# A change to a kernel

A Trainium2 kernel in raw Bass. Each change is traced through the code before it is run; then its result is given, and at the end why.

## The inputs

From the reference program:

~~~python
D_MODEL = 1024
BATCH = 1
SEQ = 1024
DEPTH = 2
N_MIXERS = 3
POOL_WINDOWS = (2, 4, 8, 16)
POOL_GROUPS = len(POOL_WINDOWS)
POOL_GROUP_DIM = D_MODEL // POOL_GROUPS
SGU_CHUNK = 128
SGU_WIDTH = D_MODEL
SGU_HEAD_DIM = 128
SGU_HEADS = SGU_WIDTH // SGU_HEAD_DIM
MLA_HEADS = 16
MLA_Q_LORA = 256
MLA_KV_LORA = 128
MLA_NOPE = 128
MLA_ROPE = 64
MLA_V = 128
ROPE_THETA = 10000.0
Q_BLOCK = 128
D_FF = 4 * D_MODEL
RMS_EPS = 1e-6
LN_EPS = 1e-5
MAX_POS_OFFSET = 4096
N_POOL_LAYERS = len(range(0, DEPTH, N_MIXERS))
N_SGU_LAYERS = len(range(1, DEPTH, N_MIXERS))
N_MLA_LAYERS = len(range(2, DEPTH, N_MIXERS))
DEPTH_2 = 1
GRID_W = 64
HEAD_DIM = 64
D_MIX = D_MODEL
A_HEADS = 8
A_KV_HEADS = 2
B_HEADS = 8
A_WIDTH = A_HEADS * HEAD_DIM
A_KV_WIDTH = A_KV_HEADS * HEAD_DIM
B_WIDTH = B_HEADS * HEAD_DIM
SPLITS = (A_WIDTH, A_KV_WIDTH, A_KV_WIDTH, A_WIDTH, B_WIDTH, B_WIDTH, B_WIDTH, B_WIDTH)
D_IN = sum(SPLITS)
AXIS_DIM = HEAD_DIM // 2
ROPE_PAIRS = AXIS_DIM // 2
def setup_inputs(seed=0):
    out = dict(first_inputs(seed))
    for name, value in second_inputs(seed + 1).items():
        if name != "x":
            out[name + "_2"] = value
    return out
def setup_inputs(seed=0):
    import zlib
    import numpy as np
    out = dict(_drawn_inputs(seed))
    spreads = {}
    factors = {'sgu_ln_g': 4.222,
     'sgu_ln_b': 8.0,
     'sgu_b_s': 2.808,
     'norm_gain_2': 8.0,
     'q_norm_a_2': 8.0,
     'k_norm_a_2': 8.0,
     'na_rpb_2': 35.89,
     'final_norm_gain_2': 7.776}
    for name, (base, spread) in spreads.items():
        noise = np.random.default_rng([zlib.crc32(name.encode()), seed]).standard_normal(out[name].shape)
        drawn = base * np.exp(spread * noise) if base else spread * noise
        out[name] = __import__('jax').numpy.asarray(drawn.astype(out[name].dtype))
    for name, factor in factors.items():
        out[name] = (out[name] * factor).astype(out[name].dtype)
    return out
~~~

## The kernel

This version passes the check below. Parts that the changes do not touch are left out, as marked.

~~~python
import concourse.bass as bass
import numpy as np
from concourse import mybir
F32 = mybir.dt.float32
F32R = mybir.dt.float32r
ALU = mybir.AluOpType
ACT = mybir.ActivationFunctionType
AX_X = mybir.AxisListType.X
P = 128
S = 1024
D = 1024
KT = D // P
NH = 2
H = S // NH
F = 4 * D
UC = 256
UNIT = KT * UC
CHUNKS = F // UC
FT = UC // P
MODS = 6 * KT
# ... lines 21 to 50 left out
STEPS = ("start opening prepare ahead split weights_lo ada mods norm pool up down values normalise_v spatial gates mix "
         "resplit spill project scale_x rotation heads v_a silu plain vals attend_start attend attend_end "
         "finish").split()
class Tally:
    def __init__(self):
        self.n = dict.fromkeys("u w c uc un a d t h b q s st n sp ada mod x g o ol r v v2 vg".split(), 0)
        self.reg, self.per = None, {}
        self.lead = 0
        self.stored = [0] * SLOTS
    def __call__(self, name, more=0):
        v = self.n[name] + more
        return self.reg * self.per[name] + v if self.reg is not None and self.per.get(name) else v
# ... lines 63 to 67 left out
    def masked(self, e):
        v = (self.n["v"] // PAIR - 4) * 4 + 2 * e + 2
        return self.reg * 4 + v if self.reg is not None else v
    def loads(self, n, first=0, ahead=0):
        v = (self.n["v"] // PAIR + 1 + ahead - first) * n
        return self.reg * (self.per["v"] // PAIR * n) + v if self.reg is not None else v
    def fill(self):
        v = self.n["u"] // STAGES + 1
        return self.reg * (self.per["u"] // STAGES) + v if self.reg is not None else v
    def loop(self, eng, count, per, body):
        start = dict(self.n)
        with eng.Fori(0, count) as i:
            self.reg, self.per = i, per
            body(i)
            self.reg = None
        for name in self.n:
            assert name == "uc" or self.n[name] == start[name] + per.get(name, 0), name
            self.n[name] = start[name] + count * per.get(name, 0)
# ... lines 86 to 88 left out
def build(nc, x_in, cols_in, const_in, ada_w, pool_w, sgu_in, sgu_ws, sgu_bs, sgu_out, w1, w2,
          rope_in, mask_in, w_in2, rpb, w_out2, out):
    top = [(nc.sbuf_base + 31) // 32 * 32]
    def sb(name, shape, dt=F32, at=None):
        size = 4 * int(np.prod(shape[1:]))
        where = top[0] if at is None else at
        if at is None:
# ... lines 96 to 104 left out
    mod = sb("mod", [P, 2, MODS])
# ... lines 106 to 210 left out
    def tile(order, i):
        return (i // KT, i % KT) if order == "down" else (i % 4 // 2, 2 * (i // 4) + i % 2)
    def sums(order, hf):
        return SUM if order == "down" or hf == 0 else SUM2
# ... lines 215 to 220 left out
    def complete(order, hf):
        return KT * (hf + 1) if order == "down" else 14 + 2 * hf
    def pooled_tile(n):
        return KT - 2 - n // 2 * 2 + n % 2
    def mod_columns(cc):
        return Dn[:, 0, cc * KT:cc * KT + KT] if cc < 2 else A[:, 0, cc * KT:cc * KT + KT]
    def row_bank(cc, h):
        return PS_ALL[0:1, (2, 4, 0)[cc] + h, :]
# ... lines 229 to 237 left out
    d_ready, d_free = sem("d_ready"), sem("d_free")
# ... lines 239 to 253 left out
    ada_half, ada_sum, mod_done = sem("ada_half"), sem("ada_sum"), sem("mod_done")
# ... lines 255 to 279 left out
    def src_in(w, c):
        return w.rearrange("(k p) n -> p k n", p=P)[:, :, bass.ds(c * UC, UC)]
    def src_values(c, kh):
        return sgu_in.rearrange("(k p) n -> p k n", p=P)[:, 4 * kh:4 * kh + 4, D + c * H:D + (c + 1) * H]
    def src_w2(l, c):
        return w2[l].rearrange("(q p) n -> p q n", p=P)[:, bass.ds(c * FT, FT), :]
    def src_ada(l, cc, q):
        return ada_w[l].rearrange("(k p) n -> p k n", p=P)[:, 2 * q:2 * q + 2, bass.ds(cc * D, D)]
# ... lines 288 to 293 left out
    def banks(n):
        tiles = (n + P - 1) // P
        return [(0, 0, tiles // 2), (1, tiles // 2, tiles - tiles // 2)]
    def probs_t(x, u, kind, k, m):
        k += neighbourhood(u % QT)[0] // 2 if kind == "B" else 0
        return x[:, (u // 4) % 2, k:k + m, (u % 4) * P:(u % 4 + 1) * P]
    def key_tiles(kind, g):
        return range(KT) if kind == "A" else range(2 * (g % 2), 2 * (g % 2) + 6)
    def width(kind, u):
        return S if kind == "A" else neighbourhood(u % QT)[1] * GRID
    def nothing(T, *_):
        pass
    def walk(eng, parts):
        do = {**dict.fromkeys(STEPS, nothing), **parts}
        T = Tally()
        def ada(l, cc, q):
            do["ada"](T, l, cc, q)
            T.add(u=1, ada=1)
        def mods(l, cc):
            do["mods"](T, l, cc)
            T.add(mod=1)
        def split(src, kind=None):
            do["split"](T, src)
            if kind != "down":
                do["weights_lo"](T, T.n["u"], T.n["w"], 0, 2)
            T.add(u=1, w=1)
            T.n["uc"], T.n["un"] = T.n["un"], T.n["u"]
        def stores(kind, *args):
            n, dmas = {"heads": lambda what, j, nf: (2 * nf, 2 if what == "q" else 8), "plain": lambda *_: (4, 2),
                       "vals": lambda head, at, n: (QT, 4 if n == P else 2)}[kind](*args)
            for i in range(n):
                T.stored[(T.n["o"] + i) % SLOTS] += dmas
        def step(kind, nxt, counts, *args):
            if nxt is not None:
                split(nxt, kind)
            else:
                T.n["uc"] = T.n["un"]
            do[kind](T, *args)
            if "o" in counts:
                stores(kind, *args)
            T.add(c=1, **counts)
        def norm(which, order="down"):
            do["norm"](T, which, order)
            count_norm(which == 4, order)
            T.add(b=16, h=16, g=1)
        A4 = dict(a=4, t=4, h=4)
        D16 = dict(d=16)
        def count_norm(dual=False, order="down"):
            T.add(q=2 * KT, s=0 if dual else adds(order, 2 * KT - 1),
                  st=2 * KT if dual else 6 if order == "pooled" else 4, n=2)
        do["start"](T)
        do["opening"](T)
        T.add(q=KT)
        do["pool"](T)
        T.add(u=21, ada=8, mod=4, w=2, c=1, b=16, g=1, d=16)
        T.n["un"] = T.n["u"]
        def mlp(l, ada_passes):
            def up(par, nxt, first=False):
                step("up", nxt, A4, par, first)
            def down(par, nxt, ahead=4):
                step("down", nxt, D16, mod[:, l, 5 * KT:6 * KT], par, ahead)
            def passes(first, count, with_ada):
                def body(i):
                    for half_pass in range(2):
                        c = 2 * (i + first) + half_pass
                        if with_ada:
                            ada(1, i, 2 * half_pass)
                            ada(1, i, 2 * half_pass + 1)
                        up(1 - half_pass, src_w2(l, c))
                        down(half_pass, src_in(w1[l], c + 2))
                    if with_ada:
                        mods(1, i)
                per = dict(u=4, uc=4, un=4, w=4, c=4, a=8, d=32, t=8, h=8)
                if with_ada:
                    per.update(u=8, uc=8, un=8, ada=4, mod=1)
                T.loop(eng, count, per, body)
            split(src_in(w1[l], 1))
            if ada_passes:
                for q in range(4):
                    ada(0, 5, q)
# ... lines 374 to 383 stand in the diff
        mlp(0, 6)
        step("down", src_values(0, 0), D16, mod[:, 0, 5 * KT:6 * KT], 1, 0, 2)
        do["spill"](T)
        T.add(sp=1)
        norm(2)
        split(src_values(0, 1))
        do["values"](T, 0, range(1))
        T.add(a=1)
        split(src_values(1, 0))
        do["values"](T, 0, range(1, 8))
        T.add(a=7)
        split(src_values(1, 1))
        do["values"](T, 1, range(5))
        T.add(a=5)
        split(src_in(sgu_in, 0))
        do["values"](T, 1, range(5, 8))
        T.add(a=3, c=4)
        do["spatial"](T)
        def mix(j):
            do["mix"](T, j)
            T.add(d=4)
        do["normalise_v"](T)
        for j in range(4):
            do["prepare"](T, j)
            T.add(h=4)
            step("gates", src_in(sgu_in, j + 1) if j < 3 else src_in(sgu_out, 0), dict(a=4), j)
            mix(j)
        do["resplit"](T)
        T.add(h=2 * KT)
        for j in range(4):
            step("project", src_in(sgu_out, j + 1) if j < 3 else src_in(w1[1], 0), dict(d=4),
                 j, mod[:, 1, 2 * KT:3 * KT], j == 0, 3)
        norm(3, "project")
        do["rotation"](T)
        mlp(1, 0)
        step("down", src_in(w_in2, 0), D16, mod[:, 1, 5 * KT:6 * KT], 1, 0, 4)
        do["spill"](T)
        T.add(sp=1)
        norm(4)
        ahead = [src_in(w_in2, c) for c in range(1, 13)] + [src_in(w_out2, c) for c in range(4)] + [LOADED] * 2
        for T.lead in range(2):
            do["ahead"](T, ahead[T.lead])
        T.lead = 2
        def nxt(j):
            return ahead[j + T.lead]
        for j in range(2):
            step("heads", nxt(j), dict(a=4, o=4, ol=4, r=4), "q", j, FT)
        step("heads", nxt(2), dict(a=2, o=2, ol=2, r=2), "k", 0, 1)
        T.add(c=-1)
        do["v_a"](T)
        T.add(a=2)
        do["vals"](T, 0, P, P)
        stores("vals", 0, P, P)
        T.add(c=1, d=8, o=8, ol=8)
        for j in (3, 4):
            step("silu", nxt(j), dict(a=4), j - 3)
        for j in (5, 6):
            step("plain", nxt(j), dict(d=4, o=4, ol=4), "q", 8 + 4 * (j - 5))
        for j in (7, 8):
            step("plain", nxt(j), dict(d=4, o=4, ol=4), "k", 4 + 4 * (j - 7))
        for j in (9, 10):
            step("vals", nxt(j), dict(d=8, o=8, ol=8), 4 + 4 * (j - 9), 0, UC)
        for j in (11, 12):
            step("silu", nxt(j) if j < 12 else None, dict(a=4), 2 + j - 11)
        do["attend_start"](T)
        for kind in "AB":
            def pair(i, first=False, last=False, kind=kind):
                do["attend"](T, kind, i, ("A" if kind == "B" else None) if first else kind, last)
                T.add(v=PAIR, v2=2 * PAIR, vg=4)
            pair(0, first=True)
            T.loop(eng, 2, dict(v=PAIR, v2=2 * PAIR, vg=4), lambda i: pair(i + 1))
            pair(3, last=True)
        do["attend_end"](T)
        split(nxt(12))
        do["resplit"](T)
        T.add(h=2 * KT)
        for j in range(4):
            step("project", nxt(13 + j) if j < 3 else None, dict(d=4), j, ones[:, 0:KT], j == 0, 5)
        do["scale_x"](T)
        count_norm()
        T.add(x=2 * KT)
# ... lines 465 to 467 left out
    def load_head(eng, T, kind, i, e, what, ahead=0):
# ... lines 469 to 494 left out
    with block:
        @block.sync
        def _(sync):
            def load(T, src):
                if src is LOADED:
# ... lines 500 to 510 left out
            def pool(T):
                for u in range(21):
                    if u == 8:
                        sync.dma_start(PW[:].rearrange("p (a n) -> p a n", a=KT), src_pool).then_inc(pool_w_loaded, 16)
                    src = src_in(w1[0], 0) if u == 20 else src_ada(0, u // 4, u % 4)
# ... lines 516 to 525 left out
            def spatial(T):
                sync.wait_ge(mod_done, T("mod"))
# ... lines 528 to 541 left out
            def store(T, i, n_dma, lo, pairs):
                sync.wait_ge(out_hi, T("o", i + 1))
                if lo is not None:
# ... lines 545 to 590 left out
            def attend(T, kind, i, before, last):
                following = ("B", 0) if last else (kind, i + 1)
                if before is not None:
# ... lines 594 to 612 left out
            def rotation(T):
                sync.wait_ge(d_free, T("d"))
                sync.wait_ge(mod_done, T("mod"))
# ... lines 616 to 623 left out
            walk(sync, dict(start=start, ahead=load, ada=lambda T, l, cc, q: load(T, src_ada(l, cc, q)),
# ... lines 625 to 628 left out
        def _(pool):
# ... lines 630 to 641 left out
            def add_squares(T, order, i):
# ... lines 643 to 650 left out
                else:
                    reach(pool, stat_done, T("st", 2 * hf if order == "down" else 0))
                first = SQ[:, (i - 1) % 2, :] if k == 1 else acc_sum[:]
                nc.gpsimd.tensor_tensor(acc_sum[:], first, SQ[:, i % 2, :], ALU.add).then_inc(sum_done, 1)
            def constant_term():
# ... lines 656 to 661 left out
                pool.wait_ge(mod_done, 1)
                nc.gpsimd.tensor_tensor(shift[:].rearrange("p (g d) -> p g d", d=2),
                                        mod[:, 0, 0:KT].rearrange("p (g d) -> p g d", d=2),
# ... lines 665 to 678 left out
            def down(T, gate, par, ahead, then=None):
                if then not in (None, 4):
                    for i in range(2 * KT):
                        add_squares(T, "down", i)
# ... lines 683 to 759 left out
            walk(pool, dict(start=start, opening=opening, pool=pool_step, down=down,
# ... lines 761 to 763 left out
        def _(act):
# ... lines 765 to 798 left out
            def norm_hi(T, which, n):
                hf, k = n // KT, n % KT
                shift = 0.0 if which == 4 else mod[:, which // 2, (which % 2) * 3 * KT + k:(which % 2) * 3 * KT + k + 1]
                act.wait_ge(tb_ready, T("b", n + 1))
                nc.scalar.activation(Hhi[:, k, half(hf)], NB[:, n % 4, :], ACT.Identity, bias=shift).then_inc(hi_done, 1)
            def completed(T, order, i, at, then):
                act.wait_ge(d_free, at)
                square(T, order, i, then == 4, 6 if then == 1 else 0)
                if order == "down":
# ... lines 808 to 825 left out
            def copy_row(cc):
                act.wait_ge(row_ready, cc + 1)
                act.wait_ge(unit_done, 4 * cc + 4)
                for h in range(2):
                    nc.scalar.activation((rows[0:1, cc, half(h)] if cc < 2 else row2[0:1, 0, half(h)]),
                                         row_bank(cc, h), ACT.Copy).then_inc(row_copied, 1)
# ... lines 832 to 836 left out
            def pool(T):
# ... lines 838 to 847 left out
                act.wait_ge(mod_done, 2)
# ... lines 849 to 856 left out
            def norm(T, which, order):
                if order != "down":
# ... lines 859 to 862 left out
                for n in range(3 if order == "down" else 0, 2 * KT):
                    norm_hi(T, which, n)
            def down(T, gate, par, ahead, then=None):
                if then is not None:
                    for i in range(2 * KT):
                        completed(T, "down", i, T("d", i + 1), then)
            def project(T, j, gate, first, then=None):
                if j == 0 and then is not None:
                    act.wait_ge(set_ready, 6)
                    nc.scalar.activation(root[:], epsc[:, 0:1], ACT.Sqrt)
                if then is not None:
                    for i in range(4):
                        completed(T, "project", 4 * j + i, T("d", i + 1), then)
            def up(T, par, first):
                for hf in range(NH):
                    for f in range(FT):
                        i = hf * FT + f
                        act.wait_ge(a_ready, T("a", i + 1))
                        if first and i == 0:
                            act.wait_ge(lo_done, T("h"))
                        reach(act, ta_ready, T("t", i - 1))
                        nc.scalar.activation(TB[:, i % 2, :], up_bank(i, first), ACT.Relu).then_inc(a_free, 1)
                        act.wait_ge(a_free, T("a", i + 1))
                        act.wait_ge(lo_done, T("h", i - 1))
                        nc.scalar.activation(TA[:, i % 2, :], TB[:, i % 2, :], ACT.Square).then_inc(ta_ready, 1)
                        act.wait_ge(ta_ready, T("t", i + 1))
                        nc.scalar.activation(Mhi[:, par, f, half(hf)], TA[:, i % 2, :], ACT.Copy).then_inc(hi_done, 1)
# ... lines 890 to 971 left out
                    nc.scalar.activation(VF[:, hf, :], A[:, hf, :], ACT.Copy).then_inc(a_free, 1)
            def vals(T, head, at, n):
                for i in range(QT):
                    slot = slot_for(T, i)
                    act.wait_ge(d_ready, T("d", i + 1))
                    nc.scalar.activation(OH[:, slot, 0:n], Dn[:, i % 4, 0:n], ACT.Copy).then_inc(out_hi, 1)
            def silu(T, j):
                for i in range(4):
                    hf, f = i // 2, i % 2
                    act.wait_ge(a_ready, T("a", i + 1))
                    act.wait_ge(out_lo, T.n["r"])
                    nc.scalar.activation(X[:, j * FT + f, half(hf)], A[:, i % 2, :], ACT.Silu).then_inc(a_free, 1)
            def exp(T, u, kind, n):
                act.wait_ge(max_done, T("v", u + 1))
                reach(act, t_ready, T("v2", 2 * u - 2))
                scores = SB_[:, 2 * (u % 2):2 * (u % 2) + 2, :].rearrange("p b n -> p (b n)")[:, 0:n]
                if kind == "B":
                    scores = SC[:, u % 2, 0:n]
                nc.scalar.activation(PE_[:, u % 2, 0:n], scores, ACT.Exp, bias=neg_max[:, u % 4:u % 4 + 1],
                                     accum_out=den[:, u % 4:u % 4 + 1]).then_inc(exp_done, 1)
            def probs_hi(T, u, kind):
                for g, first, m in banks(width(kind, u)):
                    act.wait_ge(t_ready, T("v2", 2 * u + g + 1))
                    if u % 4 == 0:
                        reach(act, o_ready, T("vg", u // 4 - 1))
                    nc.scalar.activation(probs_t(PTh, u, kind, first, m), TP[:, g, 0:m * P]
                                         .rearrange("p (k q) -> p k q", q=P), ACT.Copy).then_inc(th_done, 1)
            def lower_half(T, g):
                act.wait_ge(o_ready, T("vg", g + 1))
                reach(act, os_done, T("vg", g - 1))
                nc.scalar.activation(OT[0:HD, g % 2, :], OB[HD:P, g % 2, :], ACT.Copy).then_inc(ot_done, 1)
            def attend(T, kind, i, before, last):
                for u in range(PAIR):
                    for w, k in lagged(u, 8, kind, before):
                        if w % 4 == 3:
                            lower_half(T, w // 4)
                    for w, k in lagged(u, 3, kind, before):
                        probs_hi(T, w, k)
                    for w, k in lagged(u, 1, kind, before):
                        exp(T, w, k, width(k, w))
            def attend_end(T):
                probs_hi(T, -3, "B")
                exp(T, -1, "B", width("B", -1))
                for u in (-2, -1):
                    probs_hi(T, u, "B")
                lower_half(T, -2)
                lower_half(T, -1)
            walk(act, dict(start=start, prepare=prepare, v_a=v_a, split=split, opening=opening,
                           norm=norm, pool=pool, up=up, down=down, values=values, gates=gates,
                           normalise_v=normalise_v, resplit=resplit, project=project, scale_x=scale_x, heads=heads,
                           vals=vals, silu=silu, plain=plain, attend=attend, attend_end=attend_end))
        @block.vector
        def _(dve):
            own = [0]
            def chained(instruction):
                own[0] += 1
                instruction.then_inc(dve_own, 1)
                dve.wait_ge(dve_own, own[0])
            def start(T):
                dve.wait_ge(c_ready, 1)
            def ada(T, l, cc, q, into=None):
                s = T.n["u"] % STAGES
                total = acc if into is None else into
                if q == 0 and into is None:
                    reach(dve, ada_sum, T("mod"))
                dve.wait_ge(stage_in[s], T.fill() * 16)
                reach(dve, unit_done, T("u"))
                if q == 0:
                    nc.vector.tensor_scalar(out=total[:], in0=stage[:, s, 0:D], scalar1=c_act[:, 0:1], scalar2=None,
                                            op0=ALU.mult).then_inc(ada_half, 1)
                else:
                    nc.vector.scalar_tensor_tensor(out=total[:], in0=stage[:, s, 0:D], scalar=c_act[:, 2 * q:2 * q + 1],
                                                   in1=total[:], op0=ALU.mult, op1=ALU.add).then_inc(ada_half, 1)
                dve.wait_ge(ada_half, T("ada", 1))
                nc.vector.scalar_tensor_tensor(out=total[:], in0=stage[:, s, D:2 * D],
                                               scalar=c_act[:, 2 * q + 1:2 * q + 2], in1=total[:], op0=ALU.mult,
                                               op1=ALU.add).then_inc(unit_done, 1)
            def mods(T, l, cc):
                dve.wait_ge(ada_sum, T("mod", 1))
                b = COLS[f"ada_b{l}"][0]
# ... lines 1052 to 1057 stand in the diff
                at = slice(first * UNIT // 2, after * UNIT // 2)
                ins = nc.vector.tensor_tensor(Wlo[:, w % 2, at], stage[:, u % STAGES, at],
                                              Whi[:, w % 2, at].bitcast(F32), ALU.subtract)
                if after == 2:
                    ins.then_inc(unit_done, 1)
            def make_gain(T, which):
                if which == 4:
                    nc.vector.tensor_scalar(out=g_sq[:, :, 0], in0=col("final_g"), scalar1=0.0, scalar2=1.0,
                                            op0=ALU.mult, op1=ALU.add).then_inc(g_sq_ready, 1)
                    nc.vector.tensor_tensor(g_sq[:, :, 1], col("final_g"), col("final_g"),
                                            ALU.mult).then_inc(g_sq_ready, 1)
                    nc.vector.tensor_tensor(gain[:, 4, :], col("final_g"), col("gain2"), ALU.mult).then_inc(gain_ready, 1)
                    return
                l, sc = which // 2, (which % 2) * 3 * KT + KT
                dve.wait_ge(mod_done, T("mod"))
                nc.vector.scalar_tensor_tensor(out=gain[:, which, :], in0=mod[:, l, sc:sc + KT], scalar=1.0,
                                               in1=col(("mix_g", "mlp_g")[which % 2] + str(l)), op0=ALU.add,
                                               op1=ALU.mult).then_inc(gain_ready, 1)
            def invert(T, hf, dual=False):
                if dual:
                    dve.wait_ge(stat_done, T("st", complete("down", hf)))
                    reach(dve, std_ready, T("n", hf))
                    dve.wait_ge(std1_ready, hf + 1)
                    nc.vector.tensor_scalar(out=both[:], in0=pair_of(hf, 0), scalar1=EPS, scalar2=None,
                                            op0=ALU.mult).then_inc(dve_own, 1)
                    own[0] += 1
                    dve.wait_ge(dve_own, own[0])
                    nc.vector.tensor_tensor(both[:], both[:], pair_of(hf, 1), ALU.add) \
                        .then_inc(both_ready, 1)
                dve.wait_ge(std_ready, T("n", hf + 1))
                reach(dve, rstd_ready, T("n", hf))
                nc.vector.reciprocal(rstd[:], std[:]).then_inc(rstd_own, 1)
            def opening(T):
                dve.wait_ge(const_loaded, 16)
                for hf in range(NH):
                    dve.wait_ge(x_std, hf + 1)
                    nc.vector.reciprocal(std1[:, hf, :], std1[:, hf, :]).then_inc(x_rstd, 1)
            def normed(n):
                k = pooled_tile(n)
                for hf, bank in enumerate((B7, B6)):
                    dve.wait_ge(x_spread, hf + 1)
                    if n >= 2:
                        reach(dve, po_ready, n - 1)
                    nc.vector.scalar_tensor_tensor(out=PH[:, n % 2, PAD + hf * H:PAD + (hf + 1) * H],
                                                   in0=X[:, k, half(hf)], scalar=0.5 if k < 2 else 1.0, in1=bank,
                                                   op0=ALU.mult, op1=ALU.mult).then_inc(tb_ready, 1)
            def pooled_pair(n):
                k, x = pooled_tile(n), PH[:, n % 2]
                dve.wait_ge(tb_ready, 2 * n + 2)
                nc.vector.tensor_tensor(PO[:, k, 1:S], x[:, PAD:PAD + S - 1], x[:, PAD + 1:PAD + S], ALU.subtract)
                nc.vector.tensor_tensor(PO[:, k, 0:1], x[:, PAD:PAD + 1], x[:, PAD:PAD + 1],
                                        ALU.subtract).then_inc(po_ready, 1)
            def pooled(n):
                k = pooled_tile(n)
                group, last, reach_back = k // 2, PH[:, n % 2, :], 1
                dve.wait_ge(set_ready, 6)
                dve.wait_ge(tb_ready, 2 * n + 2)
                for j in range(group + 1):
                    chained(nc.vector.tensor_tensor(PS[:, j % 2, PAD:], last[:, PAD:],
                                                    last[:, PAD - reach_back:PAD + S - reach_back], ALU.add))
                    last, reach_back = PS[:, j % 2, :], 2 * reach_back
                chained(nc.vector.scalar_tensor_tensor(out=PO[:, k, :], in0=last[:, PAD:],
                                                       scalar=1.0 / WINDOWS[group], in1=PH[:, n % 2, PAD:],
                                                       op0=ALU.mult, op1=ALU.subtract))
                chained(nc.vector.tensor_tensor(PF[:], last[:, PAD:PAD + 16],
                                                con("invc")[:, group * 16:(group + 1) * 16], ALU.mult))
                nc.vector.tensor_tensor(PO[:, k, 0:16], PF[:], PH[:, n % 2, PAD:PAD + 16],
                                        ALU.subtract).then_inc(po_ready, 1)
            def first_mods(count, *columns):
                dve.wait_ge(ada_sum, count)
                for cc in columns:
                    at = slice(cc * KT, (cc + 1) * KT)
                    ins = nc.vector.tensor_tensor(mod[:, 0, at], mod_columns(cc), col("ada_b0")[:, at], ALU.add)
                ins.then_inc(mod_done, 1)
            def pool(T):
                for n in range(6):
                    normed(n)
                    pooled(n)
                    if n == 4:
                        first_mods(1, 0, 1)
                        T.add(mod=1)
                        make_gain(T, 0)
                        T.add(mod=-1)
# ... lines 1141 to 1148 left out
                dve.wait_ge(mod_done, 2)
                chained(nc.vector.tensor_tensor(pg[:], mod[:, 0, 2 * KT:3 * KT], col("pool_scale"), ALU.mult))
# ... lines 1151 to 1156 left out
                T.add(mod=2)
# ... lines 1158 to 1163 left out
                T.add(mod=1)
                mods(T, 0, 4)
                T.add(u=-20, ada=-8, mod=-3)
# ... lines 1167 to 1186 left out
            def norm_lo(T, which, n):
                hf, k = n // KT, n % KT
                shift = 0.0 if which == 4 else mod[:, which // 2, (which % 2) * 3 * KT + k:(which % 2) * 3 * KT + k + 1]
# ... lines 1190 to 1202 left out
            def norm(T, which, order):
                begun = 3 if order == "down" else 0
# ... lines 1205 to 1214 left out
            def up(T, par, first):
                for hf in range(NH):
                    for f in range(FT):
                        split_lo(T, hf * FT + f, Mlo[:, par, f, half(hf)], Mhi[:, par, f, half(hf)])
            def add_to_x(T, gate, then, split_at=()):
                for hf in range(NH):
                    for k in range(KT):
# ... lines 1222 to 1230 left out
                        if then is not None:
                            completed(T, i, then)
            def down(T, gate, par, ahead, then=None):
                add_to_x(T, gate, then, split_at=(4, 6))
# ... lines 1235 to 1453 left out
            walk(dve, dict(start=start, prepare=prepare, ada=ada, mods=mods, weights_lo=weights_lo,
                           opening=opening, norm=norm, pool=pool, up=up, down=down, values=values,
# ... lines 1456 to 1458 left out
        def _(pe):
# ... lines 1460 to 1469 left out
            def ada(T, l, cc, q):
                pass
            def mods(T, l, cc, total=None):
                pe.wait_ge(unit_done, T("u"))
                reach(pe, mod_done, T("mod"))
                sums_of = mod_columns(cc) if T.n["mod"] in (2, 3) else B6[:, 0:KT]
                for j in range(KT):
                    ins = nc.tensor.matmul(sums_of[:, j:j + 1], (acc if total is None else total)[:, j * P:(j + 1) * P], ones[:, 0:1],
                                           start=True, stop=True)
                ins.then_inc(ada_sum, 1)
            def stat(T, hf, squares, start, stop, weights=None):
                rhs = ones[:, 0:1] if weights is None else weights
# ... lines 1482 to 1493 left out
            def both_stats(T, i):
                hf, k = tile("down", i)
# ... lines 1496 to 1508 left out
            def completed(T, i, then):
                if i == 2:
                    reach(pe, mod_done, T("mod"))
# ... lines 1512 to 1514 left out
                elif i == 9:
                    first_seven(T, "down", 0)
                elif i == 10:
                    eighth(T, "down", 0)
# ... lines 1519 to 1521 left out
            def ada_rows(u):
                cc, q = u // 4, u % 4
# ... lines 1524 to 1528 left out
                for k in range(2):
                    for h in range(2):
                        ins = nc.tensor.matmul(row_bank(cc, h), c_act[:, 2 * q + k:2 * q + k + 1],
# ... lines 1532 to 1536 left out
            def turn_rows(cc):
                pe.wait_ge(row_copied, 2 * cc + 2)
                row = rows[0:1, cc] if cc < 2 else row2[0:1, 0]
                for j in range(KT):
                    ins = nc.tensor.matmul(mod_columns(cc)[:, j:j + 1], row[:, j * P:(j + 1) * P], ones[0:1, 0:1],
# ... lines 1542 to 1563 left out
            def norm(T, which, order):
# ... lines 1565 to 1572 left out
                if order != "down":
# ... lines 1574 to 1595 left out
            def pool(T):
# ... lines 1597 to 1599 left out
                pe.wait_ge(mod_done, 1)
# ... lines 1601 to 1603 left out
                T.add(u=16, mod=2)
                mods(T, 0, 3)
                T.add(u=-16, mod=-2)
                pool_group(T, 2)
                pool_group(T, 3)
                T.add(u=20, mod=3)
                mods(T, 0, 4, acc2)
                T.add(u=-20, mod=-3)
                pooled_stats(T, 0)
            def up(T, par, first=False):
                pe.wait_ge(unit_done, T("uc"))
                for hf in range(NH):
                    if first:
                        for k in range(KT):
                            pe.wait_ge(lo_done, T("h", hf * KT + k + 1 - 2 * KT))
                            for f in range(FT):
                                tile_of_up(T, hf, f, k, True)
                        continue
                    for f in range(FT):
                        reach(pe, a_free, T("a", hf * FT + f - A_BANKS + 1))
                        for k in range(KT):
                            tile_of_up(T, hf, f, k, False)
# ... lines 1626 to 1630 left out
            def down(T, gate, par, ahead, then=None):
                pe.wait_ge(unit_done, T("uc"))
                for hf in range(NH):
                    for k in range(KT):
                        i = hf * KT + k
                        reach(pe, d_free, T("d", i - D_BANKS + 1))
                        for f in range(FT):
                            if i == 0:
                                pe.wait_ge(lo_done, T("h", -ahead))
                            ins = product(Dn[:, i % D_BANKS, :], weights(T, f * D + k * P),
                                          (Mhi[:, par, f, half(hf)], Mlo[:, par, f, half(hf)]), f == 0, f == FT - 1)
                        ins.then_inc(d_ready, 1)
                        if then is not None:
                            completed(T, i, then)
# ... lines 1645 to 1698 left out
            def project(T, j, gate, first, then=None):
                pe.wait_ge(unit_done, T("uc"))
                for i in range(4):
# ... lines 1702 to 1711 left out
                    if then is not None and 4 * j + i == 14:
# ... lines 1713 to 1717 left out
                    if then is not None and 4 * j + i == 15:
# ... lines 1719 to 1822 left out
            def outputs(T, w, kind, zeroed=0):
# ... lines 1824 to 1834 left out
                for k, x in todo[n * part_of:n * part_of + n]:
                    ins = nc.tensor.matmul(OB[:, g % 2, :], VT[:, e, k, :], x[:, g % 2, k, :],
                                           start=k == tiles[0] and x is PTh, stop=k == tiles[-1] and x is PTl)
# ... lines 1838 to 1854 left out
            walk(pe, dict(start=start, v_a=v_a, ada=ada, mods=mods, opening=opening, norm=norm,
                          pool=pool, up=up, down=down, spatial=spatial, values=values, gates=up, mix=mix,
                          project=project, scale_x=scale_x, heads=heads, vals=vals,
                          silu=lambda T, j: up(T, 0), plain=plain, attend_start=attend_start,
# ... lines 1859 to 1891 left out
def kernel(**inputs):
# ... lines 1893 to 1896 left out
    arrays = {
# ... lines 1898 to 1909 left out
        "w1": g["mlp_w1"],
# ... lines 1911 to 1924 left out
~~~

## The check

Each version is built for the chip and then run in the instruction-level simulator with its race detector on. The run must end, and the outputs must be finite and agree with the reference within bounds. A version can fail by a data race, a semaphore race, a deadlock, NaN or inf, wrong values, a read of memory that it has not written, or a refusal by the build. The simulator fills memory that was never written with NaN and refuses most reads of bytes that still belong to an earlier tile.

## Change 1, to the kernel above

~~~diff
--- before.py
+++ after.py
@@ -374,10 +374,14 @@
             do["up"](T, 0, True)
             T.add(c=1, **A4)
             if ada_passes:
-                T.n["un"] = T.n["u"]
+                up(1, src_w2(l, 0))
                 mods(0, 5)
-                passes(0, ada_passes, True)
-            passes(ada_passes, CHUNKS // 2 - 1 - ada_passes, False)
+                down(0, src_in(w1[l], 2))
+                up(0, src_w2(l, 1))
+                down(1, src_in(w1[l], 3))
+                passes(1, ada_passes, True)
+            else:
+                passes(0, CHUNKS // 2 - 1, False)
             up(1, src_w2(l, CHUNKS - 2))
             down(0, src_w2(l, CHUNKS - 1))
         norm(1, "pooled")
@@ -1052,6 +1056,8 @@
                 sums_of = mod_columns(cc) if T.n["mod"] in (2, 3) else B6[:, 0:KT]
                 nc.vector.tensor_tensor(mod[:, l, bass.ds(cc * KT, KT)], sums_of,
                                         cols[:, bass.ds(cc * KT + b, KT)], ALU.add).then_inc(mod_done, 1)
+                if (l, cc) == (0, 5):
+                    dve.wait_ge(mod_done, T("mod", 1))
             def weights_lo(T, u, w, first, after):
                 if first == 0:
                     dve.wait_ge(w_hi, T("w", 1 + w - T.n["w"]))
~~~

### Trace

1. Hunk 1 (`mlp`):
   - The branch with `ada_passes` drops `T.n["un"] = T.n["u"]` and places `up(1, src_w2(l, 0))` before `mods(0, 5)`.
   - It then peels `down(0)`, `up(0)`, `down(1)` and runs `passes(1, 6, True)`. The tail loop becomes `passes(0, 7, False)` in an else branch.
   - Touched: weight loads, `Mhi`/`Mlo` parity, `uc`/`un`, bank B6, `acc`, `mod`.

   Hunk 2 (DVE `mods`): after the write of `mod`, DVE waits on `mod_done` when `(l, cc) == (0, 5)`.

2. Chunk coverage. `CHUNKS` is 4096/256 = 16.
   - The peeled code loads w2 0, w1 2, w2 1, w1 3, exactly what `c = 0, 1` gave.
   - The loop has `c = 2*(i+1)+half_pass`. The first trip loads w2 2, w1 4, w2 3, w1 5. A middle trip, i=3, has c=8, 9. The last, i=5, has c=12, 13 and loads w2 13 and w1 15.
   - The tail loads w2 14 and 15.
   - `ada(1, i, ...)` still takes i=0..5. For `mlp(1, 0)`, `passes(0, 7, False)` equals the former call.

3. Parity. The first `up` fills 0 and `up(1)` fills 1. `down(0)` reads chunk 0, `up(0)` fills chunk 2, and `down(1)` reads chunk 1. The loop again begins with `up(1)`. PE `down` waits `lo_done` at `T("h", -4)`; after `up(1)` added four, that value is chunk 0's completion.

4. Does the lost `un` assignment break the weight waits? Let u0 be the count after splitting w1 chunk 1, so `un` = u0.
   - Four `ada` calls give u = u0+4. The split in `up(1)` sets `uc` = u0 and `un` = u0+5.
   - `up(1)` uses w1 chunk 1, whose `weights_lo` brought `unit_done` to u0, so the wait is sufficient.
   - `down(0)`: uc = u0+5, which is w2 0. `up(0)`: uc = u0+6. `down(1)`: uc = u0+7.
   - At loop entry `un` = `u` = u0+8. One body gives u+3, +4, +7, +8, so `un` grows by 8 and the assertion in `loop` holds.

5. Stage and weight slots. Loop entry is shifted by four units and four weights. The former tail loop had `u=4`, and `fill` uses `per["u"] // STAGES`; in the earlier program that is exact only if `STAGES` divides 4. The start-dependent part is computed by `self.n["u"] // STAGES + 1`, so it follows the shift. `w % 2` is unchanged by four.

6. Can the moved `mods` deadlock?
   - PE waits `unit_done >= T("u")` = u0+5, now including w2 0. DVE issues that `weights_lo` before its `up` work, hence before its `ada_sum` wait.
   - The W slot for w2 0 is freed by the first `up`, earlier on PE.
   - PE `up(1)` needs `a_free`. ACT needs `lo_done` values that DVE's `split_lo` calls supply before DVE reaches `mods`. PE then issues the sums and DVE wakes. No cycle appears.

7. `acc` lifetime. The last `ada(0, 5, 3)` writes it and PE reads it after `up(1)`. The next writer is `ada(1, 0, 0)` in the loop, which does `reach(dve, ada_sum, T("mod"))` with T = 5, the increment from this `mods`. No peeled step contains an `ada`, so `acc` survives.

8. B6. `T.n["mod"]` is 4, so the sums go to `B6[:, 0:KT]`. `up_bank(i, first)` is left out. In the earlier program the sums followed the first `up` directly; now they come later on PE. Normal `up` works in A banks and `down` in `Dn`. The next B6 writer is `mods(1, 0)`, behind `reach(pe, mod_done, 5)`, which follows DVE's read.

9. The gate `mod[:, 0, 5*KT:6*KT]`. DVE writes it and `add_to_x` in `down(0)` now follows closely, without the former `ada` and `up` work between. The Trainium skill's VectorE page warns that a same-engine per-partition scalar read straight after its write is stale without a semaphore. The new wait is `T("mod", 1)` = 4+1 = 5, and this write's own increment brings `mod_done` to 5: pool gave `first_mods` 1, then 2, `mods(0,3)` 3, `mods(0,4)` 4. The wait neither passes early nor hangs.

10. The condition with a register `cc`. In the loop `l` is 1, so the tuple comparison is decided at 1 against 0 and the register is never compared. For (0,3) and (0,4) it is false. No build trouble follows.

11. Other counts. The peeled steps add a=8, d=32, t=8, h=8, c=4, as one body did. Totals of `mod`, `ada` and `u` after `mlp` are as before, so later constants hold. ACT's `split` and sync's `load` bodies are left out; their order comes from the same `walk`. `mlp(1, 0)` already runs `up(1)` directly after the first `up`.

12. Weighing: no fault found. The riskiest access is the gate read in the first `down`, closed by `dve.wait_ge(mod_done, T("mod", 1))`. Some risk remains in unseen handlers that might use `uc` or `un`. The forecast is a pass.

Verdict before the run: it passes the check (chance of passing: 90 in 100).

### Result

The version passed the check. It also gave the right result on a Trainium2 chip.

## Why change 1 passed

A near version failed with a data race:

~~~text
RaceCondition: Single-core race (core 0)
READ(mod_55) without proper synchronization with prior op WRITE(mod_55) which is DVE instruction #152, but this READ is only synchronized with DVE instructions through #149.
Prior Instruction I-4923 : DVE TensorTensor wait:S[ada_sum]>=5 out=[dt.float32@mod_55_set+40:[[96, 128], [1, 8]]] in=[dt.float32@banks_set+3072:[[4096, 128], [1, 8]], dt.float32@cols_49_set+48:[[186, 128], [1, 8]]] op=AluOpType.add  update:S[mod_done]++1
[cut]
~~~

From that version to this one:

~~~diff
--- before.py
+++ after.py
@@ -1057,5 +1057,5 @@
                 nc.vector.tensor_tensor(mod[:, l, bass.ds(cc * KT, KT)], sums_of,
                                         cols[:, bass.ds(cc * KT + b, KT)], ALU.add).then_inc(mod_done, 1)
-                if T.per is None:
+                if (l, cc) == (0, 5):
                     dve.wait_ge(mod_done, T("mod", 1))
             def weights_lo(T, u, w, first, after):
~~~

It could most easily have broken at the gate. `mods(0, 5)` now sits directly before `down(0, src_in(w1[l], 2))`, so DVE writes `mod` columns 40 to 47 and then reads them in `add_to_x`. A `down` split also emits no `weights_lo` at that point (`if kind != "down"`), so none stands between.

The line that holds it is `dve.wait_ge(mod_done, T("mod", 1))` under `if (l, cc) == (0, 5)`. `T.n["mod"]` is 4 there, so the wait is for 5, the value this write's own increment produces.

The near version guards the same wait with `if T.per is None`. `Tally` starts with `self.per = {}` and `loop` sets it to a dict, so by the code the test is never true and no wait is emitted. Its message names the write: I-4923, with `wait:S[ada_sum]>=5`, at `mod_55_set+40`, 8 columns; the offset 40 is 5*KT. The READ is synchronized only through DVE #149, and the write is #152. The message does not print the reader; it is likely the gate operand in `add_to_x`, whose body is partly left out.

The rule comes from the message and from the VectorE skill page: program order on one engine does not make a read after write safe. How the near version behaves on a chip is not run.

The trace in hindsight. The forecast was right. Step 9 decided it: it named the write of the gate, the shortened distance to `down(0)` and the wait at 4+1 = 5. The near version's message confirms both the hazard and, through `ada_sum>=5`, the count of 4 on entry. 

Step 8 rests on left-out lines (`up_bank`, `tile_of_up`) for the claim that normal `up` avoids B6. Step 11 leaves ACT's `split` and sync's `load` unread, and step 9 takes the gate's reader from the mostly unprinted `add_to_x`. The passing simulator run and the correct chip result found no fault from these, nor from the changed `uc`/`un` counts.

To carry over. When peeling or moving a step brings a DVE write next to a later DVE read of the same columns, check for a wait that covers that write or an explicit drain, and evaluate any Python guard around the wait against the variable's actual initial value.
